# A change to a kernel

A Trainium2 kernel in Tile for eight cores. Each change is traced through the code before it is run; then its result is given, and at the end why.

## The inputs

From the reference program:

~~~python
D_MODEL = 1024
BATCH = 1
SEQ = 512
DEPTH = 1
GRID_W = 64
CTX_LEN = 256
RET_HEADS = 8
RET_QK_DIM = 64
RET_V_DIM = 128
RET_QK_WIDTH = RET_HEADS * RET_QK_DIM
RET_V_WIDTH = RET_HEADS * RET_V_DIM
CHUNK = 128
POOL_WINDOWS = (2, 4, 8, 16)
POOL_GROUPS = len(POOL_WINDOWS)
POOL_GROUP_DIM = 128
POOL_WIDTH = POOL_GROUPS * POOL_GROUP_DIM
D_FF = 2816
CONV_K = 3
N_MOD = 6
LN_EPS = 1e-6
DEEPNORM_ALPHA = (2.0 * DEPTH) ** 0.25
DEEPNORM_BETA = (8.0 * DEPTH) ** -0.25
IN_SIZES = (RET_QK_WIDTH, RET_V_WIDTH, RET_QK_WIDTH, RET_V_WIDTH, POOL_WIDTH, D_MODEL, D_MODEL)
IN_WIDTH = sum(IN_SIZES)
KV_COLS = RET_QK_WIDTH + RET_V_WIDTH
kernel_name = "hybrid_retention_pool_convffn_dit"
_drawn_inputs = setup_float32
def setup_float32(seed: int = 0) -> dict:
    key = jax.random.key(0)
    ks = jax.random.split(key, 24)
    D = D_MODEL
    nrm = lambda k, shape, s: jax.random.normal(k, shape, jnp.float32) * s
    base_logit = jnp.log(2.0 ** (5.0 + jnp.arange(RET_HEADS, dtype=jnp.float32)) - 1.0)
    return {
        "x": nrm(ks[0], (BATCH, SEQ, D), 1.0),
        "c": nrm(ks[1], (BATCH, D), 1.0),
        "ctx": nrm(ks[2], (BATCH, CTX_LEN, D), 1.0),
        "c_ctx": nrm(ks[3], (D,), 1.0),
        "w_ada": nrm(ks[4], (DEPTH, D, N_MOD * D), D ** -0.5),
        "b_ada": nrm(ks[5], (DEPTH, N_MOD * D), 0.02),
        "w_in": nrm(ks[6], (DEPTH, D, IN_WIDTH), D ** -0.5),
        "ret_decay_logit": base_logit[None, None, :] + nrm(ks[7], (DEPTH, 2, RET_HEADS), 0.05),
        "pool_w": nrm(ks[8], (DEPTH, POOL_GROUPS, POOL_GROUP_DIM, POOL_GROUP_DIM), POOL_GROUP_DIM ** -0.5),
        "pool_scale": 1.0 + nrm(ks[9], (DEPTH, POOL_WIDTH), 0.1),
        "w_branch_ret": nrm(ks[10], (DEPTH, RET_V_WIDTH, D), RET_V_WIDTH ** -0.5),
        "w_branch_pool": nrm(ks[11], (DEPTH, POOL_WIDTH, D), POOL_WIDTH ** -0.5),
        "w_out": nrm(ks[12], (DEPTH, D, D), D ** -0.5 * DEEPNORM_BETA),
        "ln1_g": 1.0 + nrm(ks[13], (DEPTH, D), 0.02),
        "ln1_b": nrm(ks[14], (DEPTH, D), 0.02),
        "w_up": nrm(ks[15], (DEPTH, D, 2 * D_FF), D ** -0.5),
        "conv_w": nrm(ks[16], (DEPTH, CONV_K, CONV_K, 2 * D_FF), 1.0 / CONV_K),
        "conv_b": nrm(ks[17], (DEPTH, 2 * D_FF), 0.02),
        "w_down": nrm(ks[18], (DEPTH, D_FF, D), D_FF ** -0.5 * DEEPNORM_BETA),
        "ln2_g": 1.0 + nrm(ks[19], (DEPTH, D), 0.02),
        "ln2_b": nrm(ks[20], (DEPTH, D), 0.02),
    }
def setup_float32(seed=0):
    import zlib
    import numpy as np
    out = dict(_drawn_inputs(seed))
    spreads = {}
    factors = {'b_ada': 2.921,
     'pool_scale': 3.287,
     'ln1_b': 2.749,
     'conv_b': 7.778,
     'ln2_g': 2.834,
     'ln2_b': 2.95}
    for name, (base, spread) in spreads.items():
        noise = np.random.default_rng([zlib.crc32(name.encode()), seed]).standard_normal(out[name].shape)
        drawn = base * np.exp(spread * noise) if base else spread * noise
        out[name] = __import__('jax').numpy.asarray(drawn.astype(out[name].dtype))
    for name, factor in factors.items():
        out[name] = (out[name] * factor).astype(out[name].dtype)
    return out
def setup_inputs():
    return {k: jnp.asarray(v).astype(jnp.bfloat16) for k, v in setup_float32(0).items()}
~~~

## The kernel

This version passes the check below. Parts that the changes do not touch are left out, as marked.

~~~python
import math
import numpy as np
from concourse import mybir, bass
DT = mybir.dt.bfloat16
F32 = mybir.dt.float32
A = mybir.AluOpType
AF = mybir.ActivationFunctionType
X = mybir.AxisListType.X
ALPHA = 2.0 ** 0.25
EPS = 1e-6
ALL = ("core_a", "core_b", "hbm")
G = [list(range(8))]
def input_shard_spec():
    return {
        "x": (None, ALL, None),
        "ctx": (None, ALL, None),
        "c": (None, ALL),
        "c_ctx": (ALL,),
        "w_ada": (None, ALL, None),
        "ret_decay_logit": (None, None, ALL),
        "w_branch_ret": (None, None, ALL),
        "w_branch_pool": (None, None, ALL),
        "w_out": (None, ALL, None),
        "w_down": (None, ALL, None),
    }
def band_table():
    t = np.zeros((4, 128, 4, 144), np.float32)
    for g, w in enumerate((2, 4, 8, 16)):
        for i in range(512):
            lo, hi = max(i - w // 2, 0), min(i + w // 2, 512)
            for j in range(lo, hi):
                t[g, j % 128, j // 128, i - 128 * (j // 128) + 8] += 1.0 / (hi - lo)
            t[g, i % 128, i // 128, i % 128 + 8] -= 1.0
    return t
def kernel(tc, ins, outs):
# ... lines 36 to 38 left out
    V, S, P, T, SY = nc.vector, nc.scalar, nc.gpsimd, nc.tensor, nc.sync
    ident_d = nc.inline_tensor(np.eye(128, dtype=np.float32).astype(bf), name="ident_c")
    band_d = nc.inline_tensor(band_table().astype(bf), name="band_c")
    with tc.sbuf_pool(name="sb", bufs=1) as sb, tc.psum_pool(name="ps", bufs=1) as pp, tc.manual_schedule(engines=None):
# ... lines 43 to 48 left out
        def st(shape, dt=DT, name=None):
            cnt[0] += 1
            name = name or f"t{cnt[0]}"
            return sb.tile(shape, dt, name=name, tag="tag_" + share.get(name, name))
        def bank(i, shape, dt=F32, name=None):
            cnt[0] += 1
            return pp.tile(shape, dt, name=name or f"p{cnt[0]}", tag=f"b{i}")
        def after(inst, dep):
            tc.add_manual_dep(
                inst.ins, dep.ins.name,
                mybir.DependencyInfo(mybir.DependencyClass.Sync, mybir.DependencyReason.DATA),
                reason="load order")
            return inst
        def bc(v, n, axis):
            shp = list(v.shape)
            shp.insert(axis, n)
            return v.unsqueeze(axis).to_broadcast(shp)
        def TS(o, x, s1, op0, s2=None, op1=None):
            if op1 is None:
                return V.tensor_scalar(out=o, in0=x, scalar1=s1, scalar2=None, op0=op0)
            return V.tensor_scalar(out=o, in0=x, scalar1=s1, scalar2=s2, op0=op0, op1=op1)
        def TT(o, x, y, op):
            return V.tensor_tensor(out=o, in0=x, in1=y, op=op)
        def ST(o, x, sc, y, o0, o1):
            return V.scalar_tensor_tensor(out=o, in0=x, scalar=sc, in1=y, op0=o0, op1=o1)
        def act_(o, x, f, **k):
            return S.activation(out=o, in_=x, func=f, **k)
        def mm_(o, l, r, start=True, stop=True, **k):
            return T.matmul(o, lhsT=l, rhs=r, start=start, stop=stop, **k)
        w_in = ins["w_in"][0]
        def col(pid, lo, n):
            return w_in[:, bass.ds(pid * n + lo, n)].rearrange("(k p) c -> p k c", p=128)
        x0 = st([96, 1024], name="x0")
        wada = st([128, 6144], name="wada")
        ident = st([128, 128], name="ident")
        wqkv = st([128, 8, 256], name="wqkv")
        c2 = st([128, 2], name="c2")
        lgt = st([128, 2], name="lgt")
        prm = st([68, 128], name="prm")
        wp = st([128, 8, 64], name="wp")
        wg = st([128, 8, 128], name="wg")
        wga = st([128, 8, 128], name="wga")
        wgb = st([128, 8, 128], name="wgb")
        pw4 = st([128, 4, 128], name="pw4")
        wbp = st([128, 4, 128], name="wbp")
        wbr = st([128, 8, 128], name="wbr")
        wo = st([128, 1024], name="wo")
# ... lines 96 to 98 left out
        gn = st([128, 2, 512], name="gn")
        gn1 = st([128, 2, 512], name="gn1")
        band = st([128, 2560], name="band")
        SY.dma_start(out=x0[0:64, :], in_=ins["x"][0])
        SY.dma_start(out=x0[64:96, :], in_=ins["ctx"][0])
        SY.dma_start(out=wada[:, 0:2048], in_=ins["w_ada"][0][:, 0:2048])
        SY.dma_start(out=ident[:], in_=ident_d[:])
        S.dma_start(out=c2[:, 0:1], in_=ins["c"][:].rearrange("a p -> p a"))
        S.dma_start(out=c2[:, 1:2], in_=ins["c_ctx"][:].unsqueeze(1))
        S.dma_start(out=lgt[:], in_=ins["ret_decay_logit"][0].rearrange("a b -> b a").to_broadcast([128, 2]))
        S.preload_act_table_set("natural_log_exp_and_others")
        pid = nc.sync.partition_id()
        SY.dma_start(out=wqkv[:, :, 0:64], in_=col(pid, 1536, 64))
        SY.dma_start(out=wqkv[:, :, 64:128], in_=col(pid, 0, 64))
        SY.dma_start(out=wqkv[:, :, 128:256], in_=col(pid, 512, 128))
        SY.dma_start(out=prm[0:48, :], in_=ins["b_ada"][0].rearrange("(m p) -> m p", p=128))
        SY.dma_start(out=prm[48:56, :], in_=ins["ln1_g"][0].rearrange("(m p) -> m p", p=128))
        SY.dma_start(out=prm[56:64, :], in_=ins["ln1_b"][0].rearrange("(m p) -> m p", p=128))
        SY.dma_start(out=prm[64:68, :], in_=ins["pool_scale"][0].rearrange("(m p) -> m p", p=128))
        epsT = st([128, 4], F32, name="epsT")
        V.memset(epsT[:, 0:1], EPS)
        V.memset(epsT[:, 1:2], math.log(0.125))
# ... lines 121 to 128 left out
        V.memset(band[:], 0.0)
        id_f = st([32, 4], F32, name="id_f")
        dd = st([128, 896], F32, name="dd")
        P.iota(dd[:], pattern=[[1, 896]], base=-384, channel_multiplier=-1, allow_small_or_imprecise_dtypes=True)
        qp = st([64, 2, 512], F32, name="qp")
        P.iota(qp[:, 0, :], pattern=[[1, 512]], base=1, channel_multiplier=0, allow_small_or_imprecise_dtypes=True)
        P.iota(qp[:, 1, :], pattern=[[-1, 512]], base=512, channel_multiplier=0, allow_small_or_imprecise_dtypes=True)
        wpos = st([128, 2, 2], F32, name="wpos")
        P.iota(wpos[:, 0, :], pattern=[[-128, 2]], base=255, channel_multiplier=-1, allow_small_or_imprecise_dtypes=True)
        P.iota(wpos[:, 1, :], pattern=[[128, 2]], base=0, channel_multiplier=1, allow_small_or_imprecise_dtypes=True)
        hp = [st([128, 10, 66], name=f"hp{i}") for i in range(2)]
# ... lines 140 to 143 left out
        V.bn_stats(out=stt[:, 0, :], in_=x0[:, 0:512])
        V.bn_stats(out=stt[:, 1, :], in_=x0[:, 512:1024])
        mv = st([96, 2], F32, name="mv")
        V.bn_aggr(out=mv[:], in_=stt[:])
        cs0 = st([128, 2], F32, name="cs0")
        act_(cs0[:], c2[:], AF.Exp, scale=-1.0)
        rstd0 = st([96, 1], F32, name="rstd0")
        act_(rstd0[:], mv[:, 1:2], AF.Ln, bias=epsT[0:96, 0:1])
        act_(rstd0[:], rstd0[:], AF.Exp, scale=-0.5)
        lgf = st([128, 2], F32, name="lgf")
        V.tensor_copy(out=lgf[:], in_=lgt[:])
        la = st([128, 2], F32, name="la")
        ST(la[:], lgf[:], -1.0, lgf[:], A.mult, A.min)
        le = st([128, 2], F32, name="le")
        act_(le[:], la[:], AF.Exp)
        act_(le[:], le[:], AF.Ln, bias=1.0)
        TS(cs0[:], cs0[:], 1.0, A.add)
        V.reciprocal(out=cs0[:], in_=cs0[:])
        cs = st([128, 2], name="cs")
# ... lines 163 to 165 left out
        cnT = st([128, 8, 32], name="cnT")
        pT = [bank(h, [128, 4, 96], DT, name=f"pT{h}") for h in range(2)]
        for h in range(2):
            TS(xn[:, 512 * h:512 * h + 512], x0[:, 512 * h:512 * h + 512], mv[:, 0:1], A.subtract, rstd0[:], A.mult)
        pm = bank(2, [128, 16, 2], name="pm")
        for t in range(16):
            mm_(pm[:, t, :], wada[:, 128 * t:128 * t + 128], cs[:])
        for h in range(2):
            for k in range(4):
                T.transpose(pT[h][:, k, :], xn[:, 512 * h + 128 * k:512 * h + 128 * k + 128], ident[0:96, 0:96])
        pmS = st([128, 32], F32, name="pmS")
        V.tensor_copy(out=pmS[:], in_=pm[:].rearrange("p a b -> p (a b)"))
# ... lines 178 to 183 left out
        with tc.collective(replica_groups=G, shared_outs=[mg1[:], xg[:], cg[:]], sems=4) as cc:
# ... lines 185 to 187 left out
            cc.remote_dma_broadcast_einops(cg[:], cnT[:], remote_sem=cc.sems[3], repeat="R p k f -> S p k R f")
            cc.wait_inc(cc.sems[0], n, acquire=[mg1[:]])
            for h in range(2):
                cc.wait_inc(cc.sems[1 + h], n, acquire=[xg[:, 4 * h:4 * h + 4]])
            cc.wait_inc(cc.sems[3], n, acquire=[cg[:]])
        after(SY.dma_start(out=wg[:], in_=col(pid, 2048, 128)), ev_x[1])
        SY.dma_start(out=wp[:], in_=col(pid, 3072, 64))
        SY.dma_start(out=band[:].rearrange("p (a b) -> p a b", b=640)[:, :, 0:144],
                     in_=band_d[bass.ds(pid // 2, 1), :, :, :].rearrange("a p b c -> p (a b) c"))
        SY.dma_start(out=wga[:], in_=col(pid, 3584, 128))
        SY.dma_start(out=wgb[:], in_=col(pid, 4608, 128))
        SY.dma_start(out=wbr[:], in_=ins["w_branch_ret"][0].rearrange("(k p) c -> p k c", p=128))
        SY.dma_start(out=pw4[:], in_=ins["pool_w"][0].rearrange("g i o -> i g o"))
        SY.dma_start(out=wbp[:], in_=ins["w_branch_pool"][0].rearrange("(k p) c -> p k c", p=128))
        SY.dma_start(out=wada[:, 2048:4096], in_=ins["w_ada"][0][:, 2048:4096])
        pP = bank(3, [128, 68], DT, name="pP")
        T.transpose(pP[:], prm[:], ident[0:68, 0:68])
        prT = st([128, 68], F32, name="prT")
        V.tensor_copy(out=prT[:], in_=pP[:])
        lng, lnb = prT[:, 48:56], prT[:, 56:64]
        pX = bank(2, [128, 8, 64], DT, name="pX")
        for k in range(8):
            T.transpose(pX[:, k, :], x0[0:64, 128 * k:128 * k + 128], ident[0:64, 0:64])
        pwarm = bank(7, [128, 512], name="pwarm")
        for k in range(10):
            mm_(pwarm[:], wada[:, 0:128], wada[:, 512:1024], start=(k == 0), stop=(k == 9))
        V.tensor_copy(out=id_f[:], in_=ident[0:32, 0:4])
        lg = st([128, 3], F32, name="lg")
        ST(lg[:, 0:2], lgf[:], 0.0, le[:], A.min, A.subtract)
        TS(lg[:, 2:3], lg[:, 1:2], -1.0, A.mult)
        d1 = st([128, 896], F32, name="d1")
        TS(d1[:], dd[:], lg[:, 0:1], A.mult)
        ST(dd[:], dd[:], lg[:, 2:3], d1[:], A.mult, A.min)
        D = st([128, 896], F32, name="D")
        qdec = st([64, 2, 512], name="qdec")
        for b in range(2):
# ... lines 224 to 231 left out
        V.tensor_reduce(out=mod1[:].rearrange("p a b -> p (a b)"), in_=mg1[:].rearrange("p r f -> p f r"), axis=X, op=A.add)
        TT(mod1[:], mod1[:], bc(prT[:, 0:16], 2, 2), A.add)
        TS(mod1[:, 8:16, :], mod1[:, 8:16, :], 1.0, A.add)
        uT = st([128, 8, 512], name="uT")
# ... lines 236 to 253 left out
        V.tensor_copy(out=kT[:], in_=pqk[64:128, :])
# ... lines 255 to 257 left out
        sd = st([128, 4, 512], name="sd")
        pS = [bank(j, [128, 512], name=f"pS{j}") for j in range(4)]
        vm = st([128, 4], F32, name="vm")
        vp = st([128, 4, 128], name="vp")
# ... lines 262 to 267 left out
        for t in range(4):
            act_(vp[:, t, :], pv[t // 2][:, t % 2, :], AF.Identity, bias=vm[:, t:t + 1])
        for j in range(1, 4):
            TT(sd[:, j, :], pS[j][:], D[:, 384 - 128 * j:896 - 128 * j], A.mult)
        pc = bank(7, [128, 2, 192], name="pc")
        for t in range(2):
            for k in range(8):
                mm_(pc[:, t, :], ucT[:, k, 128 * t:128 * t + 128], wqkv[:, k, 64:256], start=(k == 0), stop=(k == 7))
        cm = st([128, 2], F32, name="cm")
        V.tensor_reduce(out=cm[:], in_=pc[:, :, 64:192], axis=X, op=A.add)
# ... lines 278 to 282 left out
        for t in range(2):
            act_(vc[:, t, :], pc[:, t, 64:192], AF.Identity, bias=cm[:, t:t + 1])
        qd = st([128, 512], name="qd")
        for b in range(2):
            TT(qd[64 * b:64 * b + 64, :], qT[:], qdec[:, b, :], A.mult)
        def proj(b, w, name):
            p = bank(b, [128, 512], name=name)
            for k in range(8):
                mm_(p[:], w[:, k, :], uT[:, k, :], start=(k == 0), stop=(k == 7))
            return p
        pg = proj(4, wg, "pg")
        tg = st([128, 512], F32, name="tg")
        act_(tg[:], pg[:], AF.Exp, scale=-1.0)
        act_(tg[:], tg[:], AF.Ln, bias=1.0)
        act_(tg[:], tg[:], AF.Exp, scale=-1.0)
        sg = st([128, 512], F32, name="sg")
        TT(sg[:], tg[:], pg[:], A.mult)
        pst = bank(7, [128, 128], name="pst")
        for t in range(2):
            mm_(pst[:], kd[:, t, :, :].rearrange("p a b -> p (a b)"), vc[:, t, :], start=(t == 0), stop=(t == 1))
        sT = st([128, 128], name="sT")
        V.tensor_copy(out=sT[:], in_=pst[:])
        py = [bank(5 + h, [128, 256], name=f"py{h}") for h in range(2)]
        for h in range(2):
            c = slice(256 * h, 256 * h + 256)
            for j in range(4):
                mm_(py[h][:], vp[:, j, :], sd[:, j, c], start=(j == 0), stop=False)
            mm_(py[h][:], sT[:], qd[:, c], start=False, stop=True)
        zl = [st([128, 256], name=f"zl{h}") for h in range(2)]
        zg = [st([128, 8, 256], name=f"zg{h}") for h in range(2)]
        sq = [st([128, 256], name=f"sq{h}") for h in range(2)]
# ... lines 314 to 325 left out
        for h in range(2):
            act_(rs[h][:], pvr[h][:], AF.Ln, bias=epsT[:, 0:1])
            act_(rs[h][:], rs[h][:], AF.Exp, scale=-0.5)
        ev_z = [TT(zl[h][:], z0[h][:], rs[h][:], A.mult) for h in range(2)]
        pn = st([128, 4, 64], name="pn")
        V.tensor_copy(out=pn[:], in_=ppn[:])
        pga = proj(7, wga, "pga")
        pdf = bank(3, [64, 512], name="pdf")
        for j in range(4):
            mm_(pdf[:], pn[:, j, :], band[:, 8 + 512 * j:520 + 512 * j], start=(j == 0), stop=(j == 3))
        df = st([64, 512], name="df")
        act_(df[:], pdf[:], AF.Copy)
        dg_ = st([64, 8, 512], name="dg_")
        S.preload_act_table_set("gelu_apprx_tanh_and_others")
        with tc.collective(replica_groups=G, shared_outs=[zg[0][:], zg[1][:], dg_[:]], sems=3) as cc:
            for h in range(2):
                cc.remote_dma_broadcast_einops(zg[h][:], zl[h][:], remote_sem=cc.sems[h], repeat="R p f -> S p R f")
            cc.remote_dma_broadcast_einops(dg_[:], df[:], remote_sem=cc.sems[2], repeat="R p f -> S p R f")
            for h in range(2):
                cc.wait_inc(cc.sems[h], n, acquire=[zg[h][:]])
            cc.wait_inc(cc.sems[2], n, acquire=[dg_[:]])
        after(SY.dma_start(out=wada[:, 4096:6144], in_=ins["w_ada"][0][:, 4096:6144]), ev_z[1])
        SY.dma_start(out=wo[:], in_=ins["w_out"][0])
        def load_up(h):
            return SY.dma_start(out=wup[:, :, 352 * h:352 * h + 352],
                                in_=ins["w_up"][0][:, bass.ds(pid * 352 + 2816 * h, 352)].rearrange("(k p) c -> p k c", p=128))
        load_up(0)
        for dy in range(3):
            for h in range(2):
                SY.dma_start(out=cvr[22 * dy + 11 * h:22 * dy + 11 * h + 11, :].rearrange("m (d c) -> m d c", d=3),
                             in_=ins["conv_w"][0][dy][:, bass.ds(pid * 352 + 2816 * h, 352)].rearrange("d (m c) -> m d c", c=32))
        for h in range(2):
# ... lines 358 to 368 left out
        V.tensor_copy(out=pwT[:], in_=ppw[:])
# ... lines 370 to 372 left out
        mm = [st([128, 256], name=f"mm{h}") for h in range(2)]
# ... lines 374 to 378 left out
        for hh in range(2):
# ... lines 380 to 402 left out
        ms = [st([128, 8, 2, 64], name=f"ms{q}") for q in range(4)]
        mr = [st([128, 2, 8, 64], name=f"mr{q}") for q in range(4)]
# ... lines 405 to 408 left out
        stl = st([32, 2, 64], name="stl")
        stg = st([32, 8, 2, 64], name="stg")
        cw = st([4, 704], name="cw")
        with tc.collective(replica_groups=G, shared_outs=[mg2[:]] + [m[:] for m in mr] + [zgt[:], stg[:]], sems=10) as cc:
            cc.remote_dma_broadcast_einops(mg2[:], pm2S[:], remote_sem=cc.sems[9], repeat="R p f -> S p R f")
            cc.wait_inc(cc.sems[9], n, acquire=[mg2[:]])
            for q in range(4):
                for e in range(2):
                    f = 2 * q + e
                    px = bank((1, 2, 7, 4)[f % 4], [128, 512], name=f"px{f}")
                    for h in range(2):
                        mm_(px[:, 256 * h:256 * h + 256], wo[:, 128 * f:128 * f + 128], mm[h][:])
                    src = px[:].rearrange("p (s t) -> p s t", s=8)
                    if e:
                        V.tensor_copy(out=ms[q][:, :, e, :], in_=src)
                    else:
                        act_(ms[q][:, :, e, :], src, AF.Copy)
                cc.remote_dma_broadcast_einops(mr[q][:], ms[q][:], remote_sem=cc.sems[q], rearrange="R p S e f -> S p e R f")
            for q in range(4):
                cc.wait_inc(cc.sems[q], n, acquire=[mr[q][:]])
            mod2 = st([128, 4, 8], F32, name="mod2")
            m2f = mod2[:].rearrange("p a b -> p (a b)")
            V.tensor_reduce(out=m2f, in_=mg2[:].rearrange("p r f -> p f r"), axis=X, op=A.add)
# ... lines 432 to 451 left out
            gS = st([128, 8, 4, 32], name="gS")
            for i in range(4):
                act_(gS[:, :, i, :], bc(gq[:, i, :], 32, 2), AF.Copy, scale=1.0 / 1024)
            pcv = bank(0, [128, 72], DT, name="pcv")
            T.transpose(pcv[0:96, 0:66], cvr[:], ident[0:66, 0:66])
            T.transpose(pcv[:, 66:72], cbr[:], ident[0:6, 0:6])
            cvT = st([96, 66], name="cvT")
            V.tensor_copy(out=cvT[:], in_=pcv[0:96, 0:66])
            cvb = st([128, 6], F32, name="cvb")
# ... lines 461 to 469 left out
            pcw = [None, None]
            def rank1(h):
                pcw[h] = bank((3, 7)[h], [4, 352], name=f"pcw{h}")
                for k in range(8):
                    mm_(pcw[h][:], vec[:, k, :], wup[:, k, 352 * h:352 * h + 352], start=(k == 0), stop=(k == 7))
                act_(cw[:, 352 * h:352 * h + 352], pcw[h][:], AF.Copy)
            rank1(0)
            g2b = []
            for hh in range(2):
                pg2 = bank(1 + hh, [128, 512], name=f"pg2{hh}")
                g2r = st([128, 4, 128], name=f"g2r{hh}")
                V.tensor_copy(out=g2r[:], in_=bc(g2[:, 4 * hh:4 * hh + 4], 128, 2))
# ... lines 482 to 486 left out
            for q in range(4):
# ... lines 488 to 491 left out
                for e in range(2):
                    f = 2 * q + e
                    ST(z1[:, f, :], pz[:, e, :], g1[:, f:f + 1], axT[:, f, :], A.mult, A.add)
                ev_zs = TT(zs[q][:], z1[:, 2 * q:2 * q + 2, :], bc(gp[:, 2 * q:2 * q + 2], 64, 2), A.mult)
                act_(zq[:, 2 * q:2 * q + 2, :], z1[:, 2 * q:2 * q + 2, :], AF.Square)
                cc.remote_dma_broadcast_einops(zgt[:, 2 * q:2 * q + 2], zs[q][:], remote_sem=cc.sems[4 + q], repeat="R p k f -> S p k R f")
            after(load_up(1), ev_zs)
            wd = st([128, 3, 1024], name="wd")
            SY.dma_start(out=wd[:, 0:2, :], in_=ins["w_down"][0][0:256, :].rearrange("(t p) c -> p t c", p=128))
            SY.dma_start(out=wd[0:96, 2, :], in_=ins["w_down"][0][256:352, :])
            for hh in range(2):
                for i in range(2):
                    SY.dma_start(out=gn1[64 * hh:64 * hh + 64, i, :], in_=ins[("ln1_g", "ln1_b")[i]][0:1, 512 * hh:512 * hh + 512].to_broadcast([64, 512]))
                    SY.dma_start(out=gn[64 * hh:64 * hh + 64, i, :], in_=ins[("ln2_g", "ln2_b")[i]][0:1, 512 * hh:512 * hh + 512].to_broadcast([64, 512]))
            S.preload_act_table_set("natural_log_exp_and_others")
            for i, src in enumerate((z1, zq)):
                for k in range(8):
                    mm_(pst1[:, i, :], gS[:, k].rearrange("p a b -> p (a b)"), src[:, k, :], start=(k == 0), stop=(k == 7))
# ... lines 510 to 539 left out
            ST(rw, nm2, id_f[:, 1:2], rw, A.mult, A.add)
            ST(rw, nmu, id_f[:, 3:4], rw, A.mult, A.add)
            TT(stl[:, 0, :], s, s2, A.mult)
            TT(t2, s2inv, si2, A.mult)
            TT(stl[:, 1, :], t2, rw, A.add)
            cc.remote_dma_broadcast_einops(stg[:], stl[:], remote_sem=cc.sems[8], repeat="R p a f -> S p R a f")
            for q in range(4):
                cc.wait_inc(cc.sems[4 + q], n, acquire=[zgt[:, 2 * q:2 * q + 2]])
            cc.wait_inc(cc.sems[8], n, acquire=[stg[:]])
        S.preload_act_table_set("gelu_apprx_tanh_and_others")
        mask = st([96, 32], name="mask")
        for d in range(3):
            V.tensor_copy(out=mask[32 * d:32 * d + 32, :], in_=ident[32 * d:32 * d + 32, 32 * d:32 * d + 32])
        dgw = st([96, 3, 22, 32], name="dgw")
        Rw = st([4, 8, 64], name="Rw")
        V.tensor_copy(out=Rw[:], in_=stg[0:4, :, 1, :])
        Pr = st([1, 8, 64], name="Pr")
        V.tensor_copy(out=Pr[:], in_=stg[0:1, :, 0, :])
        Pb = st([128, 8, 64], F32, name="Pb")
        tl = [(0, 128), (128, 128), (256, 96)]
        W = [st([96, 4, 660], name=f"W{i}") for i in range(3)]
# ... lines 561 to 563 left out
        ph = {}
        def up(idx):
            t, h = order[idx]
            o, n_ = tl[t]
            ph[idx] = bank(idx % 2, [128, 8, 64], name=f"ph{idx}")
            phf = ph[idx][0:n_].rearrange("p a b -> p (a b)")
            for k in range(8):
                mm_(phf, wup[:, k, 352 * h + o:352 * h + o + n_], zgt[:, k].rearrange("p r f -> p (r f)"), start=(k == 0), stop=False)
        def up_end(idx):
            t, h = order[idx]
            o, n_ = tl[t]
            phf = ph[idx][0:n_].rearrange("p a b -> p (a b)")
            mm_(phf, cw[:, 352 * h + o:352 * h + o + n_], Rw[:].rearrange("p a b -> p (a b)"), start=False, stop=True)
            hb, Wb = hp[idx % 2], W[idx % 3]
            TT(hb[0:n_, 1:9, 1:65], ph[idx][0:n_], Pb[0:n_], A.mult)
            hf = hb[:].rearrange("p a b -> p (a b)")
            i = 0
            for j in range(n_ // 32):
                for d in range(3):
                    o_, i_ = Wb[32 * d:32 * d + 32, j, 0:658], hf[32 * j:32 * j + 32, d:d + 658]
                    if i % 3 == 1:
                        act_(o_, i_, AF.Copy)
                    else:
                        V.tensor_copy(out=o_, in_=i_)
                    i += 1
        def conv(idx):
            t, h = order[idx]
            o, n_ = tl[t]
            pc_ = bank(2 + idx % 2, [128, 8, 64], name=f"pc{idx}")
            for dy in range(3):
                for j in range(n_ // 32):
                    rhs = W[idx % 3][:, j, 0:660].rearrange("p (a b) -> p a b", b=66)[:, dy:dy + 8, 0:64]
                    mm_(pc_[32 * j:32 * j + 32], dgw[:, dy, 11 * h + 4 * t + j, :], rhs,
                        start=(dy == 0), stop=(dy == 2), tile_position=(0, 32 * j))
            pcf = pc_[0:n_].rearrange("p a b -> p (a b)")
            if h == 0:
                gact[t] = st([128, 512], name=f"gact{t}")
                act_(gact[t][0:n_], pcf, AF.Gelu_apprx_tanh, bias=cvb[0:n_, t:t + 1])
            else:
                ST(act[t][0:n_], pcf, cvb[0:n_, 3 + t:4 + t], gact[t][0:n_], A.add, A.mult)
        up(0)
        pPb = bank(4, [128, 512], name="pPb")
        mm_(pPb[:], ones1[:], Pr[:].rearrange("p a b -> p (a b)"))
        act_(Pb[:].rearrange("p a b -> p (a b)"), pPb[:], AF.Copy)
        up_end(0)
        up(1)
        rank1(1)
        up_end(1)
        for dy in range(3):
            TT(dgw[:, dy], bc(mask[:], 22, 1), bc(cvT[:, 22 * dy:22 * dy + 22], 32, 2), A.mult)
        for hh in range(2):
            for t in range(3):
                n_ = 128 if t < 2 else 96
                w = wd[0:n_, t, 512 * hh:512 * hh + 512]
                P.tensor_tensor(out=w, in0=w, in1=g2b[hh][0:n_, :], op=A.mult)
        ptk = bank(5, [128, 512], DT, name="ptk")
        dup = st([1, 2, 2, 64], F32, name="dup")
        pms = bank(6, [128, 2], name="pms")
        msn = st([128, 2], F32, name="msn")
        axn = st([128, 512], name="axn")
        xnn = st([128, 512], F32, name="xnn")
# ... lines 625 to 647 left out
        ds_ = [st([128, 8, 128], name=f"ds{q}") for q in range(4)]
        dr = [st([128, 8, 128], name=f"dr{q}") for q in range(4)]
        pz2 = bank(7, [128, 512], name="pz2")
        st2 = st([128, 4, 6], F32, name="st2")
        pdb = {0: (4, 5), 1: (6, 0), 2: (1, 2), 3: (3, 4)}
        pd = {}
        def down(q, ts):
            for e in range(2):
                if (q, e) not in pd:
                    pd[q, e] = bank(pdb[q][e], [128, 4, 128], name=f"pd{q}{e}")
                for rr in range(4):
                    r = 4 * e + rr
                    for t in ts:
                        n_ = tl[t][1]
                        for hh in range(2):
                            mm_(pd[q, e][64 * hh:64 * hh + 64, rr, :], act[t][0:n_, 64 * r:64 * r + 64],
                                wd[0:n_, t, 512 * hh + 128 * q:512 * hh + 128 * q + 128],
                                start=(t == 0), stop=(t == 2), tile_position=(0, 64 * hh))
        with tc.collective(replica_groups=G, shared_outs=[d[:] for d in dr], sems=4) as cc:
            def send(q):
                act_(ds_[q][:, 0:4, :], pd[q, 0][:], AF.Copy)
                V.tensor_copy(out=ds_[q][:, 4:8, :], in_=pd[q, 1][:])
                cc.remote_dma_broadcast_einops(dr[q][:], ds_[q][:], remote_sem=cc.sems[q], rearrange="R p S f -> S p R f")
            def reduce_(q):
                c = slice(128 * q, 128 * q + 128)
                mm_(pz2[:, c], ident[:], axn[:, c], start=True, stop=False)
                for r in range(8):
                    mm_(pz2[:, c], ident[:], dr[q][:, r, :], start=False, stop=(r == 7))
                V.bn_stats(out=st2[:, q, :], in_=pz2[:, c])
            conv(4)
            conv(5)
            for q in range(4):
                down(q, (0, 1, 2))
                send(q)
            S.preload_act_table_set("natural_log_exp_and_others")
            for q in range(4):
                cc.wait_inc(cc.sems[q], n, acquire=[dr[q][:]])
            for q in range(4):
                reduce_(q)
        mv2 = st([128, 2], F32, name="mv2")
        V.bn_aggr(out=mv2[:], in_=st2[:])
# ... lines 689 to 692 left out
        V.tensor_copy(out=fin[:, 0:2], in_=pmv[:])
# ... lines 694 to 697 left out
        on = [st([128, 256], name=f"on{h}") for h in range(2)]
        og = st([128, 8, 512], name="og")
        with tc.collective(replica_groups=G, shared_outs=[og[:]], sems=2) as cc:
# ... lines 701 to 706 left out
            for h in range(2):
                cc.wait_inc(cc.sems[h], n, acquire=[og[:, :, 256 * h:256 * h + 256]])
        for hh in range(2):
            (SY if hh else S).dma_start(out=out[0].rearrange("(r t) (h c) -> h t r c", t=64, h=2)[hh], in_=og[64 * hh:64 * hh + 64])
~~~

## The check

Each version is built for the chip and then run in the instruction-level simulator with its race detector on. The run must end, and the outputs must be finite and agree with the reference within bounds. A version can fail by a data race, a semaphore race, a deadlock, NaN or inf, wrong values, a read of memory that it has not written, or a refusal by the build. The simulator fills memory that was never written with NaN and refuses most reads of bytes that still belong to an earlier tile. Tile gives a tile its slot at its first write; tiles of one tag take their slots in the order in which the code first writes them, while other ready work may be reordered; a deadlock over slots is found when the kernel is built.

## Change 1, to the kernel above

~~~diff
--- before.py
+++ after.py
@@ -84,7 +84,8 @@
         wqkv = st([128, 8, 256], name="wqkv")
         c2 = st([128, 2], name="c2")
         lgt = st([128, 2], name="lgt")
-        prm = st([68, 128], name="prm")
+        prm = st([48, 128], name="prm")
+        prn = st([20, 128], name="prn")
         wp = st([128, 8, 64], name="wp")
         wg = st([128, 8, 128], name="wg")
         wga = st([128, 8, 128], name="wga")
@@ -111,10 +112,10 @@
         SY.dma_start(out=wqkv[:, :, 0:64], in_=col(pid, 1536, 64))
         SY.dma_start(out=wqkv[:, :, 64:128], in_=col(pid, 0, 64))
         SY.dma_start(out=wqkv[:, :, 128:256], in_=col(pid, 512, 128))
-        SY.dma_start(out=prm[0:48, :], in_=ins["b_ada"][0].rearrange("(m p) -> m p", p=128))
-        SY.dma_start(out=prm[48:56, :], in_=ins["ln1_g"][0].rearrange("(m p) -> m p", p=128))
-        SY.dma_start(out=prm[56:64, :], in_=ins["ln1_b"][0].rearrange("(m p) -> m p", p=128))
-        SY.dma_start(out=prm[64:68, :], in_=ins["pool_scale"][0].rearrange("(m p) -> m p", p=128))
+        P.dma_start(out=prm[:], in_=ins["b_ada"][0].rearrange("(m p) -> m p", p=128))
+        SY.dma_start(out=prn[0:8, :], in_=ins["ln1_g"][0].rearrange("(m p) -> m p", p=128))
+        SY.dma_start(out=prn[8:16, :], in_=ins["ln1_b"][0].rearrange("(m p) -> m p", p=128))
+        SY.dma_start(out=prn[16:20, :], in_=ins["pool_scale"][0].rearrange("(m p) -> m p", p=128))
         epsT = st([128, 4], F32, name="epsT")
         V.memset(epsT[:, 0:1], EPS)
         V.memset(epsT[:, 1:2], math.log(0.125))
@@ -150,13 +151,6 @@
         rstd0 = st([96, 1], F32, name="rstd0")
         act_(rstd0[:], mv[:, 1:2], AF.Ln, bias=epsT[0:96, 0:1])
         act_(rstd0[:], rstd0[:], AF.Exp, scale=-0.5)
-        lgf = st([128, 2], F32, name="lgf")
-        V.tensor_copy(out=lgf[:], in_=lgt[:])
-        la = st([128, 2], F32, name="la")
-        ST(la[:], lgf[:], -1.0, lgf[:], A.mult, A.min)
-        le = st([128, 2], F32, name="le")
-        act_(le[:], la[:], AF.Exp)
-        act_(le[:], le[:], AF.Ln, bias=1.0)
         TS(cs0[:], cs0[:], 1.0, A.add)
         V.reciprocal(out=cs0[:], in_=cs0[:])
         cs = st([128, 2], name="cs")
@@ -167,6 +161,13 @@
         pT = [bank(h, [128, 4, 96], DT, name=f"pT{h}") for h in range(2)]
         for h in range(2):
             TS(xn[:, 512 * h:512 * h + 512], x0[:, 512 * h:512 * h + 512], mv[:, 0:1], A.subtract, rstd0[:], A.mult)
+        lgf = st([128, 2], F32, name="lgf")
+        V.tensor_copy(out=lgf[:], in_=lgt[:])
+        la = st([128, 2], F32, name="la")
+        ST(la[:], lgf[:], -1.0, lgf[:], A.mult, A.min)
+        le = st([128, 2], F32, name="le")
+        act_(le[:], la[:], AF.Exp)
+        act_(le[:], le[:], AF.Ln, bias=1.0)
         pm = bank(2, [128, 16, 2], name="pm")
         for t in range(16):
             mm_(pm[:, t, :], wada[:, 128 * t:128 * t + 128], cs[:])
@@ -199,9 +200,20 @@
         SY.dma_start(out=wbr[:], in_=ins["w_branch_ret"][0].rearrange("(k p) c -> p k c", p=128))
         SY.dma_start(out=pw4[:], in_=ins["pool_w"][0].rearrange("g i o -> i g o"))
         SY.dma_start(out=wbp[:], in_=ins["w_branch_pool"][0].rearrange("(k p) c -> p k c", p=128))
-        SY.dma_start(out=wada[:, 2048:4096], in_=ins["w_ada"][0][:, 2048:4096])
+        for i in range(2, 4):
+            SY.dma_start(out=wada[:, 1024 * i + 1024 * (i - 2):1024 * i + 1024 * (i - 2) + 2048],
+                         in_=ins["w_ada"][0][:, 1024 * i + 1024 * (i - 2):1024 * i + 1024 * (i - 2) + 2048])
+        SY.dma_start(out=wo[:], in_=ins["w_out"][0])
+        V.tensor_copy(out=id_f[:], in_=ident[0:32, 0:4])
+        lg = st([128, 3], F32, name="lg")
+        ST(lg[:, 0:2], lgf[:], 0.0, le[:], A.min, A.subtract)
+        TS(lg[:, 2:3], lg[:, 1:2], -1.0, A.mult)
+        d1 = st([128, 896], F32, name="d1")
+        TS(d1[:], dd[:], lg[:, 0:1], A.mult)
+        P.scalar_tensor_tensor(out=dd[:], in0=dd[:], scalar=lg[:, 2:3], in1=d1[:], op0=A.mult, op1=A.min)
         pP = bank(3, [128, 68], DT, name="pP")
-        T.transpose(pP[:], prm[:], ident[0:68, 0:68])
+        T.transpose(pP[:, 0:48], prm[:], ident[0:48, 0:48])
+        T.transpose(pP[:, 48:68], prn[:], ident[0:20, 0:20])
         prT = st([128, 68], F32, name="prT")
         V.tensor_copy(out=prT[:], in_=pP[:])
         lng, lnb = prT[:, 48:56], prT[:, 56:64]
@@ -211,13 +223,6 @@
         pwarm = bank(7, [128, 512], name="pwarm")
         for k in range(10):
             mm_(pwarm[:], wada[:, 0:128], wada[:, 512:1024], start=(k == 0), stop=(k == 9))
-        V.tensor_copy(out=id_f[:], in_=ident[0:32, 0:4])
-        lg = st([128, 3], F32, name="lg")
-        ST(lg[:, 0:2], lgf[:], 0.0, le[:], A.min, A.subtract)
-        TS(lg[:, 2:3], lg[:, 1:2], -1.0, A.mult)
-        d1 = st([128, 896], F32, name="d1")
-        TS(d1[:], dd[:], lg[:, 0:1], A.mult)
-        ST(dd[:], dd[:], lg[:, 2:3], d1[:], A.mult, A.min)
         D = st([128, 896], F32, name="D")
         qdec = st([64, 2, 512], name="qdec")
         for b in range(2):
@@ -269,6 +274,16 @@
             act_(vp[:, t, :], pv[t // 2][:, t % 2, :], AF.Identity, bias=vm[:, t:t + 1])
         for j in range(1, 4):
             TT(sd[:, j, :], pS[j][:], D[:, 384 - 128 * j:896 - 128 * j], A.mult)
+        def proj(b, w, name):
+            p = bank(b, [128, 512], name=name)
+            for k in range(8):
+                mm_(p[:], w[:, k, :], uT[:, k, :], start=(k == 0), stop=(k == 7))
+            return p
+        pg = proj(4, wg, "pg")
+        tg = st([128, 512], F32, name="tg")
+        act_(tg[:], pg[:], AF.Exp, scale=-1.0)
+        act_(tg[:], tg[:], AF.Ln, bias=1.0)
+        act_(tg[:], tg[:], AF.Exp, scale=-1.0)
         pc = bank(7, [128, 2, 192], name="pc")
         for t in range(2):
             for k in range(8):
@@ -285,29 +300,19 @@
         qd = st([128, 512], name="qd")
         for b in range(2):
             TT(qd[64 * b:64 * b + 64, :], qT[:], qdec[:, b, :], A.mult)
-        def proj(b, w, name):
-            p = bank(b, [128, 512], name=name)
-            for k in range(8):
-                mm_(p[:], w[:, k, :], uT[:, k, :], start=(k == 0), stop=(k == 7))
-            return p
-        pg = proj(4, wg, "pg")
-        tg = st([128, 512], F32, name="tg")
-        act_(tg[:], pg[:], AF.Exp, scale=-1.0)
-        act_(tg[:], tg[:], AF.Ln, bias=1.0)
-        act_(tg[:], tg[:], AF.Exp, scale=-1.0)
-        sg = st([128, 512], F32, name="sg")
-        TT(sg[:], tg[:], pg[:], A.mult)
+        py = [bank(5 + h, [128, 256], name=f"py{h}") for h in range(2)]
+        for h in range(2):
+            for j in range(4):
+                mm_(py[h][:], vp[:, j, :], sd[:, j, 256 * h:256 * h + 256], start=(j == 0), stop=False)
         pst = bank(7, [128, 128], name="pst")
         for t in range(2):
             mm_(pst[:], kd[:, t, :, :].rearrange("p a b -> p (a b)"), vc[:, t, :], start=(t == 0), stop=(t == 1))
         sT = st([128, 128], name="sT")
         V.tensor_copy(out=sT[:], in_=pst[:])
-        py = [bank(5 + h, [128, 256], name=f"py{h}") for h in range(2)]
-        for h in range(2):
-            c = slice(256 * h, 256 * h + 256)
-            for j in range(4):
-                mm_(py[h][:], vp[:, j, :], sd[:, j, c], start=(j == 0), stop=False)
-            mm_(py[h][:], sT[:], qd[:, c], start=False, stop=True)
+        sg = st([128, 512], F32, name="sg")
+        TT(sg[:], tg[:], pg[:], A.mult)
+        for h in range(2):
+            mm_(py[h][:], sT[:], qd[:, 256 * h:256 * h + 256], start=False, stop=True)
         zl = [st([128, 256], name=f"zl{h}") for h in range(2)]
         zg = [st([128, 8, 256], name=f"zg{h}") for h in range(2)]
         sq = [st([128, 256], name=f"sq{h}") for h in range(2)]
@@ -329,12 +334,12 @@
         ev_z = [TT(zl[h][:], z0[h][:], rs[h][:], A.mult) for h in range(2)]
         pn = st([128, 4, 64], name="pn")
         V.tensor_copy(out=pn[:], in_=ppn[:])
-        pga = proj(7, wga, "pga")
         pdf = bank(3, [64, 512], name="pdf")
         for j in range(4):
             mm_(pdf[:], pn[:, j, :], band[:, 8 + 512 * j:520 + 512 * j], start=(j == 0), stop=(j == 3))
         df = st([64, 512], name="df")
-        act_(df[:], pdf[:], AF.Copy)
+        ev_df = act_(df[:], pdf[:], AF.Copy)
+        pga = proj(7, wga, "pga")
         dg_ = st([64, 8, 512], name="dg_")
         S.preload_act_table_set("gelu_apprx_tanh_and_others")
         with tc.collective(replica_groups=G, shared_outs=[zg[0][:], zg[1][:], dg_[:]], sems=3) as cc:
@@ -344,12 +349,11 @@
             for h in range(2):
                 cc.wait_inc(cc.sems[h], n, acquire=[zg[h][:]])
             cc.wait_inc(cc.sems[2], n, acquire=[dg_[:]])
-        after(SY.dma_start(out=wada[:, 4096:6144], in_=ins["w_ada"][0][:, 4096:6144]), ev_z[1])
-        SY.dma_start(out=wo[:], in_=ins["w_out"][0])
         def load_up(h):
             return SY.dma_start(out=wup[:, :, 352 * h:352 * h + 352],
                                 in_=ins["w_up"][0][:, bass.ds(pid * 352 + 2816 * h, 352)].rearrange("(k p) c -> p k c", p=128))
-        load_up(0)
+        after(load_up(0), ev_df)
+        load_up(1)
         for dy in range(3):
             for h in range(2):
                 SY.dma_start(out=cvr[22 * dy + 11 * h:22 * dy + 11 * h + 11, :].rearrange("m (d c) -> m d c", d=3),
@@ -412,20 +416,6 @@
         with tc.collective(replica_groups=G, shared_outs=[mg2[:]] + [m[:] for m in mr] + [zgt[:], stg[:]], sems=10) as cc:
             cc.remote_dma_broadcast_einops(mg2[:], pm2S[:], remote_sem=cc.sems[9], repeat="R p f -> S p R f")
             cc.wait_inc(cc.sems[9], n, acquire=[mg2[:]])
-            for q in range(4):
-                for e in range(2):
-                    f = 2 * q + e
-                    px = bank((1, 2, 7, 4)[f % 4], [128, 512], name=f"px{f}")
-                    for h in range(2):
-                        mm_(px[:, 256 * h:256 * h + 256], wo[:, 128 * f:128 * f + 128], mm[h][:])
-                    src = px[:].rearrange("p (s t) -> p s t", s=8)
-                    if e:
-                        V.tensor_copy(out=ms[q][:, :, e, :], in_=src)
-                    else:
-                        act_(ms[q][:, :, e, :], src, AF.Copy)
-                cc.remote_dma_broadcast_einops(mr[q][:], ms[q][:], remote_sem=cc.sems[q], rearrange="R p S e f -> S p e R f")
-            for q in range(4):
-                cc.wait_inc(cc.sems[q], n, acquire=[mr[q][:]])
             mod2 = st([128, 4, 8], F32, name="mod2")
             m2f = mod2[:].rearrange("p a b -> p (a b)")
             V.tensor_reduce(out=m2f, in_=mg2[:].rearrange("p r f -> p f r"), axis=X, op=A.add)
@@ -452,6 +442,20 @@
             gS = st([128, 8, 4, 32], name="gS")
             for i in range(4):
                 act_(gS[:, :, i, :], bc(gq[:, i, :], 32, 2), AF.Copy, scale=1.0 / 1024)
+            for q in range(4):
+                for e in range(2):
+                    f = 2 * q + e
+                    px = bank((1, 2, 7, 4)[f % 4], [128, 512], name=f"px{f}")
+                    for h in range(2):
+                        mm_(px[:, 256 * h:256 * h + 256], wo[:, 128 * f:128 * f + 128], mm[h][:])
+                    src = px[:].rearrange("p (s t) -> p s t", s=8)
+                    if e:
+                        V.tensor_copy(out=ms[q][:, :, e, :], in_=src)
+                    else:
+                        act_(ms[q][:, :, e, :], src, AF.Copy)
+                cc.remote_dma_broadcast_einops(mr[q][:], ms[q][:], remote_sem=cc.sems[q], rearrange="R p S e f -> S p e R f")
+            for q in range(4):
+                cc.wait_inc(cc.sems[q], n, acquire=[mr[q][:]])
             pcv = bank(0, [128, 72], DT, name="pcv")
             T.transpose(pcv[0:96, 0:66], cvr[:], ident[0:66, 0:66])
             T.transpose(pcv[:, 66:72], cbr[:], ident[0:6, 0:6])
@@ -473,7 +477,6 @@
                 for k in range(8):
                     mm_(pcw[h][:], vec[:, k, :], wup[:, k, 352 * h:352 * h + 352], start=(k == 0), stop=(k == 7))
                 act_(cw[:, 352 * h:352 * h + 352], pcw[h][:], AF.Copy)
-            rank1(0)
             g2b = []
             for hh in range(2):
                 pg2 = bank(1 + hh, [128, 512], name=f"pg2{hh}")
@@ -495,14 +498,6 @@
                 ev_zs = TT(zs[q][:], z1[:, 2 * q:2 * q + 2, :], bc(gp[:, 2 * q:2 * q + 2], 64, 2), A.mult)
                 act_(zq[:, 2 * q:2 * q + 2, :], z1[:, 2 * q:2 * q + 2, :], AF.Square)
                 cc.remote_dma_broadcast_einops(zgt[:, 2 * q:2 * q + 2], zs[q][:], remote_sem=cc.sems[4 + q], repeat="R p k f -> S p k R f")
-            after(load_up(1), ev_zs)
-            wd = st([128, 3, 1024], name="wd")
-            SY.dma_start(out=wd[:, 0:2, :], in_=ins["w_down"][0][0:256, :].rearrange("(t p) c -> p t c", p=128))
-            SY.dma_start(out=wd[0:96, 2, :], in_=ins["w_down"][0][256:352, :])
-            for hh in range(2):
-                for i in range(2):
-                    SY.dma_start(out=gn1[64 * hh:64 * hh + 64, i, :], in_=ins[("ln1_g", "ln1_b")[i]][0:1, 512 * hh:512 * hh + 512].to_broadcast([64, 512]))
-                    SY.dma_start(out=gn[64 * hh:64 * hh + 64, i, :], in_=ins[("ln2_g", "ln2_b")[i]][0:1, 512 * hh:512 * hh + 512].to_broadcast([64, 512]))
             S.preload_act_table_set("natural_log_exp_and_others")
             for i, src in enumerate((z1, zq)):
                 for k in range(8):
@@ -541,16 +536,27 @@
             ST(rw, nmu, id_f[:, 3:4], rw, A.mult, A.add)
             TT(stl[:, 0, :], s, s2, A.mult)
             TT(t2, s2inv, si2, A.mult)
-            TT(stl[:, 1, :], t2, rw, A.add)
+            ev_st = TT(stl[:, 1, :], t2, rw, A.add)
             cc.remote_dma_broadcast_einops(stg[:], stl[:], remote_sem=cc.sems[8], repeat="R p a f -> S p R a f")
             for q in range(4):
                 cc.wait_inc(cc.sems[4 + q], n, acquire=[zgt[:, 2 * q:2 * q + 2]])
             cc.wait_inc(cc.sems[8], n, acquire=[stg[:]])
+        rank1(0)
+        rank1(1)
         S.preload_act_table_set("gelu_apprx_tanh_and_others")
         mask = st([96, 32], name="mask")
         for d in range(3):
             V.tensor_copy(out=mask[32 * d:32 * d + 32, :], in_=ident[32 * d:32 * d + 32, 32 * d:32 * d + 32])
         dgw = st([96, 3, 22, 32], name="dgw")
+        for dy in range(3):
+            TT(dgw[:, dy], bc(mask[:], 22, 1), bc(cvT[:, 22 * dy:22 * dy + 22], 32, 2), A.mult)
+        wd = st([128, 3, 1024], name="wd")
+        after(SY.dma_start(out=wd[:, 0:2, :], in_=ins["w_down"][0][0:256, :].rearrange("(t p) c -> p t c", p=128)), ev_st)
+        SY.dma_start(out=wd[0:96, 2, :], in_=ins["w_down"][0][256:352, :])
+        for hh in range(2):
+            for i in range(2):
+                SY.dma_start(out=gn1[64 * hh:64 * hh + 64, i, :], in_=ins[("ln1_g", "ln1_b")[i]][0:1, 512 * hh:512 * hh + 512].to_broadcast([64, 512]))
+                SY.dma_start(out=gn[64 * hh:64 * hh + 64, i, :], in_=ins[("ln2_g", "ln2_b")[i]][0:1, 512 * hh:512 * hh + 512].to_broadcast([64, 512]))
         Rw = st([4, 8, 64], name="Rw")
         V.tensor_copy(out=Rw[:], in_=stg[0:4, :, 1, :])
         Pr = st([1, 8, 64], name="Pr")
@@ -565,7 +571,7 @@
         def up(idx):
             t, h = order[idx]
             o, n_ = tl[t]
-            ph[idx] = bank(idx % 2, [128, 8, 64], name=f"ph{idx}")
+            ph[idx] = bank(idx % 4, [128, 8, 64], name=f"ph{idx}")
             phf = ph[idx][0:n_].rearrange("p a b -> p (a b)")
             for k in range(8):
                 mm_(phf, wup[:, k, 352 * h + o:352 * h + o + n_], zgt[:, k].rearrange("p r f -> p (r f)"), start=(k == 0), stop=False)
@@ -589,7 +595,7 @@
         def conv(idx):
             t, h = order[idx]
             o, n_ = tl[t]
-            pc_ = bank(2 + idx % 2, [128, 8, 64], name=f"pc{idx}")
+            pc_ = bank(5 + idx % 2, [128, 8, 64], name=f"pc{idx}")
             for dy in range(3):
                 for j in range(n_ // 32):
                     rhs = W[idx % 3][:, j, 0:660].rearrange("p (a b) -> p a b", b=66)[:, dy:dy + 8, 0:64]
@@ -602,23 +608,20 @@
             else:
                 ST(act[t][0:n_], pcf, cvb[0:n_, 3 + t:4 + t], gact[t][0:n_], A.add, A.mult)
         up(0)
+        up(1)
         pPb = bank(4, [128, 512], name="pPb")
         mm_(pPb[:], ones1[:], Pr[:].rearrange("p a b -> p (a b)"))
         act_(Pb[:].rearrange("p a b -> p (a b)"), pPb[:], AF.Copy)
         up_end(0)
-        up(1)
-        rank1(1)
         up_end(1)
-        for dy in range(3):
-            TT(dgw[:, dy], bc(mask[:], 22, 1), bc(cvT[:, 22 * dy:22 * dy + 22], 32, 2), A.mult)
         for hh in range(2):
             for t in range(3):
                 n_ = 128 if t < 2 else 96
                 w = wd[0:n_, t, 512 * hh:512 * hh + 512]
                 P.tensor_tensor(out=w, in0=w, in1=g2b[hh][0:n_, :], op=A.mult)
-        ptk = bank(5, [128, 512], DT, name="ptk")
+        ptk = bank(4, [128, 512], DT, name="ptk")
         dup = st([1, 2, 2, 64], F32, name="dup")
-        pms = bank(6, [128, 2], name="pms")
+        pms = bank(7, [128, 2], name="pms")
         msn = st([128, 2], F32, name="msn")
         axn = st([128, 512], name="axn")
         xnn = st([128, 512], F32, name="xnn")
@@ -649,7 +652,7 @@
         dr = [st([128, 8, 128], name=f"dr{q}") for q in range(4)]
         pz2 = bank(7, [128, 512], name="pz2")
         st2 = st([128, 4, 6], F32, name="st2")
-        pdb = {0: (4, 5), 1: (6, 0), 2: (1, 2), 3: (3, 4)}
+        pdb = {0: (0, 1), 1: (2, 3), 2: (4, 0), 3: (1, 2)}
         pd = {}
         def down(q, ts):
             for e in range(2):
@@ -668,6 +671,7 @@
                 act_(ds_[q][:, 0:4, :], pd[q, 0][:], AF.Copy)
                 V.tensor_copy(out=ds_[q][:, 4:8, :], in_=pd[q, 1][:])
                 cc.remote_dma_broadcast_einops(dr[q][:], ds_[q][:], remote_sem=cc.sems[q], rearrange="R p S f -> S p R f")
+                cc.wait_inc(cc.sems[q], n, acquire=[dr[q][:]])
             def reduce_(q):
                 c = slice(128 * q, 128 * q + 128)
                 mm_(pz2[:, c], ident[:], axn[:, c], start=True, stop=False)
@@ -675,14 +679,18 @@
                     mm_(pz2[:, c], ident[:], dr[q][:, r, :], start=False, stop=(r == 7))
                 V.bn_stats(out=st2[:, q, :], in_=pz2[:, c])
             conv(4)
+            down(0, (0, 1))
             conv(5)
-            for q in range(4):
+            down(1, (0, 1))
+            for q in range(2):
+                down(q, (2,))
+                send(q)
+            for q in range(2, 4):
                 down(q, (0, 1, 2))
                 send(q)
+                reduce_(q - 2)
             S.preload_act_table_set("natural_log_exp_and_others")
-            for q in range(4):
-                cc.wait_inc(cc.sems[q], n, acquire=[dr[q][:]])
-            for q in range(4):
+            for q in range(2, 4):
                 reduce_(q)
         mv2 = st([128, 2], F32, name="mv2")
         V.bn_aggr(out=mv2[:], in_=st2[:])
~~~

### Trace

1. The diff, hunk by hunk.
 - `prm` becomes [48,128]; new `prn` [20,128]. Two transposes fill `pP` (b3). `b_ada` loads on `P`.
 - `lgf/la/le` move below the `xn` writes.
 - `wada` 2048:6144 and `wo` load early; `id_f/lg/d1/dd` move up, with the `dd` update on `P`.
 - `pg` (b4) and `tg` go ahead of `pc` (b7). The `py` (b5, b6) groups are split around `pst` (b7), and `sg` moves later.
 - `pga` (b7) follows `df`. `load_up(0)` and `load_up(1)` follow `ev_df`.
 - The `px`/`ms`/`mr` block (b1, 2, 7, 4; sems 0-3) follows `gS`.
 - `rank1(0)` and `rank1(1)` (b3, b7) follow the collective. `dgw` moves up; `wd`, `gn`, `gn1` loads move down behind `ev_st`.
 - `ph` takes b0-b3, `pc_` b5/b6, `ptk` b4, `pms` b7, and `pdb` is renumbered.
 - `send` gains its `wait_inc`; `down` for q=0,1 is split by `ts`; `reduce_` is interleaved.

2. Parameters. `prm[:]` takes 48×128 = 6144 values, which is N_MOD·1024. `prn` rows 0:8, 8:16 and 16:20 take 1024, 1024 and 512 values, so every row is written. Columns 0:48 and 48:68 of `pP` come from `ident[0:48, 0:48]` and `ident[0:20, 0:20]`, so `prT[:, 48:56]` is still `ln1_g`. Does the second transpose's clear harm the first? Only bits are cleared and nothing accumulates, so the data stays. The growth is 256 bytes per partition.

3. Early loads. For i=2 the slice is 2048:4096; for i=3 it is 3072+1024 = 4096:6144. Together they cover what the two old loads covered. `pm` and `pwarm` read only 0:2048. `wo` is written before its `px` reads. The tag map `share` is left out, so any shared slot behind `wo`, `wd` or `dgw` cannot be checked.

4. `lgf` and `le` are written before `lg` reads them, and `lg[:, 2:3]` and `d1` before the `P` instruction. That instruction has fp32 SBUF operands only, so the ban on PSUM for GpSimd is not met. Whether this opcode exists on that engine the Trainium skill does not say; elementwise tensor work there is described. `dd` was also filled by `P.iota`, and each partition reads only its own row, so no other Q7 core's output is read.

5. Attention. Is b4 still held when `pg` is first written? The `pv` banks are left out, but their `vp` readers precede `pg` in the code. `pg` stays live until `sg`, with no printed b4 tile in between. `py[0]` opens in b5 and `py[1]` in b6. `pst` uses b7 once `pc` has been read by `cm` and `vc`. The final `py[h]` matmul has `start=False`; no other `start=True` reaches b5 or b6 in between except that tile's own j=0. These two split groups sit in different banks, so both sums survive. `sT` depends on `pst`, which does not wait on `sg`; there is no cycle.

6. `pga` in b7 follows `pdf` in b3; both have complete inputs. `wup` halves 0:352 and 352:704 are disjoint parts of one tile, loaded before `rank1` and `up`.

7. The middle collective. Every core still sends and waits on sems 0-3 and 9 exactly once. `mr` is used for `pz` in left-out lines after the new position. Each `px` half is one complete matmul per 256 columns, so clearing the bank's bits while opening the second half loses nothing. The left-out lines before `gS` cannot be checked for banks held across it.

8. FFN front. `rank1` writes `cw` before `up_end` reads it. `pcw[1]` in b7 is drained by its `act_`. `dgw` needs `mask` and `cvT`, both written earlier. `wd` rows 0:128 of tiles 0 and 1 and rows 0:96 of tile 2 are loaded before the `P.tensor_tensor` loop and before `down`.

9. Banks at the tail. `ph4` is b0 and `ph5` b1; no printed line after `pd` begins calls `up_end`, so those readers lie in the omitted part. q=0 takes b0/b1, q=1 b2/b3, q=2 b4/b0, q=3 b1/b2. b0 is reused by `pd[2,1]` after `send(0)` reads `pd[0,0]`; b1 and b2 are reused after `send(0)` and `send(1)`. `conv(4)` and `conv(5)` use b5 and b6. `pz2` in b7 follows `pms`. No slot cycle is visible.

10. The tail semaphores: `send(q)` sends on `cc.sems[q]` and waits on the same one once, before any `reduce_(q)`. `reduce_(0)` and `reduce_(1)` follow sends 2 and 3. Each 128-column group of `pz2` runs from start to stop before the next opens, so the shared bank b7 is safe there.

11. Does the split of `down` keep its partial sums? `pd[q, e]` is [128,4,128] fp32: 4·128·4 = 2048 bytes, one whole bank. The flags are `start=(t == 0), stop=(t == 2)`, with `rr` outside `t`. In the passing version ts=(0,1,2): rr=0 runs t=0,1,2 to its end before rr=1 opens. Only finished data lose their bits.

12. The new order by hand for q=0, e=0, hh=0 (partitions 0:64, b0). `down(0, (0, 1))`:
 - rr=0: t=0 start clears the bank's bits in quadrants 0 and 1, writes columns 0:128 and sets their bits; t=1 adds.
 - rr=1: t=0 start clears the bits of the whole bank again, columns 0:128 included, then writes 128:256; t=1 adds.
 - rr=2 and rr=3 do the same; after rr=3 only columns 384:512 have bits set.

 Then `down(0, (2,))`, with no start:
 - rr=0: t=2 finds columns 0:128 clear and overwrites; the t=0 and t=1 products are lost.
 - rr=1 and rr=2 lose theirs likewise; rr=3 finds its bits set and adds properly.

 The Trainium skill's page on PSUM states exactly this: a second `first_mm` in the same bank × quadrant clears the open group's bits, and its next matmul overwrites, with no error raised.

13. Does column tiling spare it? hh=1 writes partitions 64:128, separate quadrants, and shows the same sequence there. e=1 is another bank with the same sequence, and q=1 repeats it in b2/b3. Does anything between restore the bits? `conv(5)` writes b6 and `down(1, (0, 1))` writes b2/b3; neither touches b0/b1. q=2 and q=3 use all of ts in one call and are right.

14. Size of the error. For q=0 and q=1, three of every four rank blocks keep only the 96 rows of t=2 out of 352, on every core. `send` copies those sums, `reduce_` adds the eight shares, and the last layer norm uses them. The values are finite. About three eighths of the output elements lose roughly 73 percent of the FFN terms, while the norm statistics shift for the affected tokens. Every matmul is legal by itself, all addresses have been written, and Tile orders the accesses.

15. Weighing. The lost partial sums of step 12 occur on every schedule that keeps the code's matmul order. The open points, tags in left-out lines and the `P` opcode, show no printed fault. The forecast is a run that ends with finite but wrong outputs.

Verdict before the run: it gives wrong values (chance of passing: 4 in 100).

### Result

The version was refused by the build.

~~~text
ValueError: I-258: Engine Pool is invalid for TensorScalarPtr instruction. Must be DVE. A scalar_tensor_tensor runs only on the Vector engine (DVE), and the compiler refuses the program. Use nc.vector.scalar_tensor_tensor
~~~

## Trying a fix

The build refuses a `TensorScalarPtr` instruction on engine Pool: `scalar_tensor_tensor` runs only on the Vector engine. One printed line issues it there, `P.scalar_tensor_tensor(out=dd[:], ...)`. The change wrote it in place of `ST(dd[:], ...)`, which goes through `V`. Step 4 left this opcode open. The repair needs the same operation on `V` at the new, early position, after `lg` and `d1`; no other printed line gives Pool this operation, and `P.tensor_tensor` stood in the passing version. Behind the refusal stands the fault of step 12: `start=(t == 0)` opens four groups in each bank before t=2 closes them. Only the first matmul in each bank and `hh` half may clear the bits, hence `rr == 0` in the flag; later `rr` columns are disjoint and overwrite on clear bits.

~~~diff
--- before.py
+++ after.py
@@ -211,5 +211,5 @@
         d1 = st([128, 896], F32, name="d1")
         TS(d1[:], dd[:], lg[:, 0:1], A.mult)
-        P.scalar_tensor_tensor(out=dd[:], in0=dd[:], scalar=lg[:, 2:3], in1=d1[:], op0=A.mult, op1=A.min)
+        ST(dd[:], dd[:], lg[:, 2:3], d1[:], A.mult, A.min)
         pP = bank(3, [128, 68], DT, name="pP")
         T.transpose(pP[:, 0:48], prm[:], ident[0:48, 0:48])
@@ -666,5 +666,5 @@
                             mm_(pd[q, e][64 * hh:64 * hh + 64, rr, :], act[t][0:n_, 64 * r:64 * r + 64],
                                 wd[0:n_, t, 512 * hh + 128 * q:512 * hh + 128 * q + 128],
-                                start=(t == 0), stop=(t == 2), tile_position=(0, 64 * hh))
+                                start=(t == 0 and rr == 0), stop=(t == 2), tile_position=(0, 64 * hh))
         with tc.collective(replica_groups=G, shared_outs=[d[:] for d in dr], sems=4) as cc:
             def send(q):
~~~

`ST` restores an instruction that the passing version built. In `down`, rr=0, t=0 clears each bank half once; rr=1 to 3 overwrite on clear bits at t=0 and add at t=1 and t=2, whether the call is split or whole. The new risk is a tool objection to opening columns without a start. Banks and shared tags in left-out lines may still hide a slot cycle or a stale read. Passing is more likely than not. Chance of passing: 72 in 100.

The patched version stopped with an error in the simulator.

~~~text
concourse.bass_interp.WorkerFailure: Worker process crashed during simulation: 1 (exit code 1), 2 (exit code 1), 3 (exit code 1), 4 (exit code 1), 5 (exit code 1), 6 (exit code 1), 7 (exit code 1), 8 (exit code 1)
Worker 1 raised RuntimeError: I-1309: start=False matmul into pd00_1228 outside an open accumulation group in that PSUM bank (none started, already stopped, or the data belongs to another group): missing start=True?
(The other workers' errors are in this exception's `raised`, and on stderr.)
~~~

### A second try, on top of the first

The build's refusal is gone. The first try's account of the lost sums holds, but its flag fell short: the simulator refuses a `start=False` matmul into `pd00_1228` outside an open group. The flag starts only columns 0:128, by rr=0. The next, rr=1 at t=0, writes columns 128:256 with no start; once `down(0, (2,))` gives rr=0 its stop, rr=1 at t=2 has no group open. With `start=(t == 0)` each `rr` has its own start, yet the split calls leave four sums unfinished per bank half, and each start clears the bits of the one before. A repair must run each `rr` from t=0 to t=2 before the next starts. So only the split calls go, and the interleaving of `send` and `reduce_` stays.

~~~diff
--- before.py
+++ after.py
@@ -666,5 +666,5 @@
                             mm_(pd[q, e][64 * hh:64 * hh + 64, rr, :], act[t][0:n_, 64 * r:64 * r + 64],
                                 wd[0:n_, t, 512 * hh + 128 * q:512 * hh + 128 * q + 128],
-                                start=(t == 0 and rr == 0), stop=(t == 2), tile_position=(0, 64 * hh))
+                                start=(t == 0), stop=(t == 2), tile_position=(0, 64 * hh))
         with tc.collective(replica_groups=G, shared_outs=[d[:] for d in dr], sems=4) as cc:
             def send(q):
@@ -680,9 +680,7 @@
                 V.bn_stats(out=st2[:, q, :], in_=pz2[:, c])
             conv(4)
-            down(0, (0, 1))
             conv(5)
-            down(1, (0, 1))
             for q in range(2):
-                down(q, (2,))
+                down(q, (0, 1, 2))
                 send(q)
             for q in range(2, 4):
~~~

Every `rr` group now starts at t=0 and stops at t=2 before the next one in its bank half, as in the passing version, so no sum is cleared and no matmul lacks its group. Banks b0 to b4 are still reused only after the matching `send`, and `reduce_` still runs behind its wait. What remains is a fault that the crash hid: wrong values or a race resting on left-out lines. That weighs little. Chance of passing: 87 in 100.

The patched version passed the check.

The patched version passed in the simulator; it was not run on a chip. It cures both faults and gives up the split of `down` around `conv(5)` and the move of the `dd` update to `P`. "A repair must run each `rr` from t=0 to t=2 before the next starts" is too strong: by the Trainium skill's PSUM page, one start per bank and quadrant keeps the sums, and the first try left each `rr` its own stop. The sentence that banks b0 to b4 are reused only after the matching `send` is too wide: among the `pd` tiles only b0, b1 and b2 are used twice. b3 and b4 hold one `pd` tile each, and b4 held `ptk` before, whose readers are in left-out lines. No run tested the two mended hunks one by one.

## Why change 1 failed

The rule that decides the refusal comes from the message: the operation behind `ST` belongs to the Vector engine. Operands and data order play no part. Before the change the `dd` update went through `V`, so the rule was met.

The second rule is that of step 12: a start clears the bits of its whole bank and quadrants. Before the change each call of `down` took t=0, 1 and 2 together, so every `rr` sum was finished before the next start; only finished data lost their bits. The first try's run adds the simulator's own condition, as the message puts it for these matmuls: one without a start needs an open group in its bank. The message lists three possible reasons and names the matmul only as I-1309. One start at rr=0 with a stop for every `rr` fails the condition once rr=0 has had its stop, which comes before rr=1's last matmul. The refused build never reached this second fault.

On a chip. The build refuses this version, so no program exists and nothing reaches a chip.

The trace in hindsight. Step 4 went wrong: it left open whether the opcode exists on that engine and went on, and step 15 listed it as an open point with no printed fault. An unchecked opcode was thus treated as legal. Step 15's forecast of a run that ends, and the verdict of wrong values, were therefore false: the build refused the version and nothing ran. The printed code offered a warning: the wrapper `ST` uses only `V.scalar_tensor_tensor`, and in the printed lines of the passing kernel `P` does only `iota` and `tensor_tensor`. That made the new line the diff's one novel compute instruction on that engine (the other new `P` line is a DMA), and a refusal comes before any numerical fault.

Steps 11 and 12 found a second fault, in the split of `down`. Its wrong values were never seen in a run: the build refused the failing version, and the first try, which changed the start flag, stopped with an error. The patched version no longer splits the calls, so the order that step 11 describes is back. Step 14's "three eighths of the output elements" counts all outputs: three of four rank blocks in two of the four q, 3/4 of 2/4.

To carry over. When a change moves an instruction to another engine, settle first whether that engine takes that opcode; a scalar_tensor_tensor belongs on the Vector engine only, and a refusal by the build precedes any fault in the values. When sums that share a PSUM bank are split over calls, check the start and the stop together.
